# A change to a kernel

A Trainium2 kernel in raw Bass. Each change is traced through the code before it is run; then its result is given, and at the end why.

## The inputs

From the reference program:

~~~python
D_MODEL = 1024
BATCH = 1
SEQ = 256
DEPTH = 2
GRID_W = 64
CTX_LEN = 256
N_MIXERS = 3
MOD_CHUNKS = 6
NORM_EPS = 1e-6
SGU_CHUNK = 128
SGU_WIDTH = 2 * D_MODEL
SGU_GROUPS = 8
SGU_GROUP_DIM = SGU_WIDTH // SGU_GROUPS
POOL_WINDOWS = (2, 4, 8, 16)
POOL_WIDTH = D_MODEL
POOL_GROUPS = len(POOL_WINDOWS)
POOL_GROUP_DIM = POOL_WIDTH // POOL_GROUPS
HEAD_DIM = 128
N_Q_HEADS = D_MODEL // HEAD_DIM
N_KV_HEADS = 2
Q_PER_KV = N_Q_HEADS // N_KV_HEADS
AXIS_DIM = HEAD_DIM // 2
ROPE_THETA = 10000.0
ATTN_BLOCK = 128
PEER_HEADS = 8
PEER_KEYS = 128
PEER_EXPERTS = PEER_KEYS * PEER_KEYS
PEER_TOPK = 16
PEER_QDIM = 256
PEER_HALF = PEER_QDIM // 2
PEER_CHUNK = 128
kernel_name = 'hybrid_diffusion_sgu_pool_gqa_peer'
_drawn_inputs = setup_inputs
def setup_inputs(seed: int = 0) -> dict:
    key = jax.random.key(seed)
    ks = iter(jax.random.split(key, 32))
    def nrm(shape, scale):
        return jax.random.normal(next(ks), shape, jnp.float32) * scale
    d = D_MODEL
    n_sgu = len(range(0, DEPTH, N_MIXERS))
    n_pool = len(range(1, DEPTH, N_MIXERS))
    n_attn = len(range(2, DEPTH, N_MIXERS))
    qkv_w = (N_Q_HEADS + 2 * N_KV_HEADS) * HEAD_DIM
    return {
        'x': nrm((BATCH, SEQ, d), 1.0),
        'c': nrm((BATCH, d), 1.0),
        'ctx': nrm((BATCH, CTX_LEN, d), 1.0),
        'c_ctx': nrm((d,), 1.0),
        'ada_w': nrm((DEPTH, d, MOD_CHUNKS * d), 0.5 * d ** -0.5),
        'ada_b': nrm((DEPTH, MOD_CHUNKS * d), 0.02),
        'norm1_g': 1.0 + nrm((DEPTH, d), 0.05),
        'norm2_g': 1.0 + nrm((DEPTH, d), 0.05),
        'sgu_w_in': nrm((n_sgu, d, 2 * SGU_WIDTH), d ** -0.5),
        'sgu_v_gain': 1.0 + nrm((n_sgu, SGU_WIDTH), 0.05),
        'sgu_w_s': nrm((n_sgu, SGU_GROUPS, SGU_CHUNK, SGU_CHUNK), SGU_CHUNK ** -0.5),
        'sgu_b_s': 1.0 + nrm((n_sgu, SGU_GROUPS, SGU_CHUNK), 0.05),
        'sgu_w_out': nrm((n_sgu, SGU_WIDTH, d), SGU_WIDTH ** -0.5),
        'pool_w_in': nrm((n_pool, d, POOL_WIDTH), d ** -0.5),
        'pool_w_grp': nrm((n_pool, POOL_GROUPS, POOL_GROUP_DIM, POOL_GROUP_DIM), POOL_GROUP_DIM ** -0.5),
        'pool_scale': 1.0 + nrm((n_pool, POOL_WIDTH), 0.05),
        'pool_w_out': nrm((n_pool, POOL_WIDTH, d), POOL_WIDTH ** -0.5),
        'attn_w_qkv': nrm((n_attn, d, qkv_w), d ** -0.5),
        'attn_q_gain': 1.0 + nrm((n_attn, HEAD_DIM), 0.05),
        'attn_k_gain': 1.0 + nrm((n_attn, HEAD_DIM), 0.05),
        'attn_w_o': nrm((n_attn, N_Q_HEADS * HEAD_DIM, d), (N_Q_HEADS * HEAD_DIM) ** -0.5),
        'peer_w_q': nrm((DEPTH, d, PEER_HEADS * PEER_QDIM), d ** -0.5),
        'peer_k1': nrm((DEPTH, PEER_HEADS, PEER_KEYS, PEER_HALF), PEER_HALF ** -0.5),
        'peer_k2': nrm((DEPTH, PEER_HEADS, PEER_KEYS, PEER_HALF), PEER_HALF ** -0.5),
        'peer_u': nrm((DEPTH, PEER_EXPERTS, d), d ** -0.5),
        'peer_v': nrm((DEPTH, PEER_EXPERTS, d), PEER_HEADS ** -0.5),
        'final_gain': 1.0 + nrm((d,), 0.05),
    }
def setup_inputs(seed=0):
    import zlib
    import numpy as np
    out = dict(_drawn_inputs(seed))
    spreads = {}
    factors = {'norm2_g': 2.966, 'sgu_v_gain': 4.01, 'sgu_b_s': 4.168, 'pool_scale': 4.04}
    for name, (base, spread) in spreads.items():
        noise = np.random.default_rng([zlib.crc32(name.encode()), seed]).standard_normal(out[name].shape)
        drawn = base * np.exp(spread * noise) if base else spread * noise
        out[name] = __import__('jax').numpy.asarray(drawn.astype(out[name].dtype))
    for name, factor in factors.items():
        out[name] = (out[name] * factor).astype(out[name].dtype)
    return out
~~~

## The kernel

This version passes the check below. Parts that the changes do not touch are left out, as marked.

~~~python
from contextlib import ExitStack
import concourse.bass as bass
import numpy as np
from concourse import mybir
P = 128
D = 1024
KT = D // P
T = 256
TT = T // P
LAYERS = 2
CHUNKS = 6
EPS = 1e-6
SGU_W = 2048
SGU_FT = SGU_W // P
# ... lines 15 to 18 left out
HK = HEADS * TOPK
PG = 4
PAD = 8
EXP_TILES = KEYS
RAW = 4
BANKS = 4
HALF = 512
# ... lines 26 to 29 left out
POOL_ORDER = [6, 7, 4, 5, 2, 3, 0, 1]
STREAM = [("w_v", 0, 16), ("w_u", 0, 16), ("w_out", 0, 16), ("w_q", 0, 16), ("u", 0, EXP_TILES), ("v", 0, EXP_TILES),
          ("p_in", 1, 8), ("p_out", 1, 8), ("w_q", 1, 16), ("u", 1, EXP_TILES), ("v", 1, EXP_TILES)]
BASE = {}
TOTAL = 0
for _name, _layer, _tiles in STREAM:
    BASE[_name, _layer] = TOTAL
    TOTAL += _tiles
def build(nc, xt_d, c_d, ada_d, adab_d, n1_d, n2_d, fg_d, w_in_d, vg_d, ws_d, bs_d, w_out_d, p_in_d, p_grp_d,
# ... lines 39 to 44 left out
    for layer in range(LAYERS):
# ... lines 46 to 49 left out
    with ctx:
        def sb(name, shape, dt=fp32, at=None):
            return (at or ctx).enter_context(nc.sbuf_tensor(name, shape, dt))
        def sem(name):
            return ctx.enter_context(nc.semaphore(name))
        XT = sb("XT", [P, KT, T])
        with ExitStack() as one:
            raw = [sb(f"raw{s}", [P, KT * P], at=one) for s in range(RAW)]
        wL = [sb(f"wL{s}", [P, KT * P], f32r) for s in range(RAW)]
        wH = [sb(f"wH{s}", [P, KT * P], f32r) for s in range(RAW)]
# ... lines 60 to 63 left out
        hH, hL = hX[:, :, 0, :], hX[:, :, 1, :]
# ... lines 65 to 85 left out
        ps = sb("ps", [P, KT])
# ... lines 87 to 89 left out
        mean_w = sb("mean_w", [P, P])
        ident = sb("ident", [P, P])
# ... lines 92 to 101 left out
        with ExitStack() as mix:
            UV = sb("UV", [P, 32, T], at=mix)
            gH = sb("gH", [P, SGU_FT, T], f32r, at=mix)
            gL = sb("gL", [P, SGU_FT, T], f32r, at=mix)
# ... lines 106 to 111 left out
            Z = sb("Z", [P, KT, PAD + T + PAD], at=mix)
# ... lines 113 to 117 left out
        with ExitStack() as ad:
# ... lines 119 to 122 left out
            acc_s = sb("acc_s", [P, 3, D], at=ad)
# ... lines 124 to 127 left out
        with ExitStack() as ad:
            ada_v = [sb(f"ada_v{x}", [P, D], at=ad) for x in range(4)]
            acc_v = sb("acc_v", [P, 5, D], at=ad)
        with ExitStack() as tk:
            sb("under_topk", [P, 80 * T], at=tk)
            S = sb("S", [P, TT, 2 * HEADS, KEYS], at=tk)
# ... lines 134 to 149 left out
        ring = [ctx.enter_context(nc.psum_tensor(f"ring{b}", [P, 512], fp32)) for b in range(BANKS)]
        O = [ctx.enter_context(nc.psum_tensor(f"O{b}", [P, 512], fp32)) for b in range(4)]
# ... lines 152 to 162 left out
        s_acc = sem("s_acc")
        s_modp = sem("s_modp")
# ... lines 165 to 167 left out
        s_l0 = sem("s_l0")
        s_l1 = sem("s_l1")
        s_low = sem("s_low")
        s_low_p = sem("s_low_p")
        s_pe = sem("s_pe")
        s_bank_a = sem("s_bank_a")
        s_bank_v = sem("s_bank_v")
# ... lines 175 to 177 left out
        s_std = sem("s_std")
        s_inv = sem("s_inv")
        s_rstd = sem("s_rstd")
        s_first_l = sem("s_first_l")
        s_first_r = sem("s_first_r")
        s_xn = sem("s_xn")
        s_hf = sem("s_hf")
        s_hH = sem("s_hH")
# ... lines 186 to 193 left out
        s_gf = sem("s_gf")
        s_gH = sem("s_gH")
        s_gL = sem("s_gL")
# ... lines 197 to 208 left out
        s_oc_a = sem("s_oc_a")
        s_oc_v = sem("s_oc_v")
        s_ot = sem("s_ot")
        s_pooled = sem("s_pooled")
        s_pg = sem("s_pg")
        s_late = sem("s_late")
        s_vstep = sem("s_vstep")
# ... lines 216 to 222 stand in the diff
            at = (layer * CHUNKS + chunk) * KT + j
            return mod[:, at:at + n]
        first_loads = [(csT[:, :], c_d), (adab[:, :], adab_d), (n1[:, :], n1_d)]
        small_loads = [(n2[:, :], n2_d), (fg[:, :], fg_d), (vg[:, :], vg_d), (ps[:, :], ps_d), (bs[:, :, :], bs_d),
                       (ws[:, :, :], ws_d)]
        FIRST, SMALL = 16 * len(first_loads), 16 * len(small_loads)
        NORMS = 2 * LAYERS + 1
        ADA_FRONT, ADA_U0, ADA_V0, ADA_U1 = 2 * KT, 5 * KT, 6 * KT, 11 * KT
        ADA_U = (ADA_U0, ADA_U1)
# ... lines 232 to 236 left out
        W_V, W_U, W_OUT = BASE["w_v", 0], BASE["w_u", 0], BASE["w_out", 0]
# ... lines 238 to 240 left out
        HALVES = (0, BASE["p_in", 1] - BASE["u", 0])
        BY_POOL = (BASE["u", 0], BASE["u", 1] - SEARCH)
        WHOLE = (BASE["u", 0] + SEARCH, BASE["u", 1] + SEARCH - (BASE["p_in", 1] - BASE["u", 0] - SEARCH))
        @block.sync
        def _(sp):
            def load(src, base, i, s, first=False):
                if not first:
                    sp.wait_ge(s_pe, 4 * i + (base + s - 3))
                tile = src[s] if first else src[ds(4 * i + s, 1)]
                sp.dma_start(raw[s % RAW][:, :], tile).then_inc(s_raw[s % RAW], 16)
            def load_ada(place, m):
                sp.wait_ge(s_acc, m - len(place) + 1)
                sp.dma_start(place[m % len(place)][:, :], ada_d[m]).then_inc(s_ada[m % 4], 16)
            def load_ada_v(x, k):
                sp.wait_ge(s_acc, KT * x + (ADA_V0 + k - 3))
# ... lines 256 to 258 left out
            for m in range(ADA_FRONT):
                sp.dma_start(ada_f[m][:, :], ada_d[(m + KT) % ADA_FRONT]).then_inc(s_front[m], 16)
# ... lines 261 to 280 left out
            for t in range(16):
                load(stream_dram["w_out", 0], W_OUT, t // 4, t % 4)
                if t in ADA_W_OUT:
                    if t == ADA_W_OUT[0]:
                        sp.wait_ge(s_gf, SGU_FT)
# ... lines 286 to 319 left out
        def _(pool):
            pool.memset(ident[:, :], 0.0).then_inc(s_const, 1)
            pool.memset(mean_w[:, :], 1.0 / D).then_inc(s_const, 1)
# ... lines 323 to 329 left out
            def low_second(base, i, s, n=1):
                pool.wait_ge(s_h, 4 * i + (base + s + 1))
                nc.gpsimd.tensor_tensor(wL[s % RAW][:, HALF:], raw[s % RAW][:, HALF:], wH[s % RAW][:, HALF:].bitcast(fp32),
                                        ALU.subtract).then_inc(s_l1, n)
            def front_low(s):
                pool.wait_ge(s_h, s + 1)
                nc.gpsimd.tensor_tensor(wL[s][:, 0:HALF], raw[s][:, 0:HALF], wH[s][:, 0:HALF].bitcast(fp32),
                                        ALU.subtract).then_inc(s_first_l, 1)
            pool.wait_ge(s_acc, ADA_FRONT)
            def low_whole(base, i, s):
                pool.wait_ge(s_h, 4 * i + (base + s + 1))
                nc.gpsimd.tensor_tensor(wL[s % RAW][:, :], raw[s % RAW][:, :], wH[s % RAW][:, :].bitcast(fp32),
                                        ALU.subtract).then_inc(s_low_p, 1)
            for layer in range(LAYERS):
# ... lines 344 to 355 left out
                if layer == 0:
                    pool.wait_ge(s_acc, ADA_U1)
                    pool.dma_start(UV[:, 0:8, :], p_grp_d).then_inc(s_late, 16)
                    pool.wait_ge(s_pe, BASE["v", 0] + 116)
# ... lines 360 to 362 left out
        def _(act):
            def split_high(base, i, s):
                act.wait_ge(s_raw[s % RAW], 16 * i + (base + s) // 4 * 16 + 16)
                nc.scalar.activation(wH[s % RAW][:, :], raw[s % RAW][:, :], ACT.Copy).then_inc(s_h, 1)
            def ahead(base, i, s):
                split_high(base, i, s + 3)
            def square(j):
                return nc.scalar.activation(sq[:, j, :], XT[:, j, :], ACT.Square).then_inc(s_sq, 1)
            def root(n):
                act.wait_ge(s_ms, n + 1)
                for tt in range(TT):
                    nc.scalar.activation(std[:, tt:tt + 1], O[tt][:, 0:1], ACT.Sqrt, bias=eps[:, :]).then_inc(s_std, 1)
            def norm(n):
# ... lines 376 to 380 left out
                if n < NORMS - 1:
                    for k in range(KT):
                        act.wait_ge(s_xn, KT * n + k + 1)
                        nc.scalar.activation(hH[:, k, :], sq[:, k, :], ACT.Identity,
                                             bias=modcol(n // 2, 3 * (n % 2), k, 1)).then_inc(s_hH, 1)
            def gated_high(f, count):
                act.wait_ge(s_gf, count)
                nc.scalar.activation(gH[:, f, :], UV[:, SGU_FT + f, :], ACT.Copy).then_inc(s_gH, 1)
            def warm():
                nc.scalar.activation(tick[:, 6:7], eps[:, :], ACT.Gelu)
            def warm_root():
                nc.scalar.activation(tick[:, 6:7], eps[:, :], ACT.Sqrt)
# ... lines 393 to 401 left out
            for layer in range(LAYERS):
                if layer == 0:
                    warm()
                    with act.Fori(0, 16 // 4) as i:
                        for s in range(4):
                            ahead(W_V, i, s)
                            act.wait_ge(s_pe, 4 * i + (W_V + s + 1))
                            nc.scalar.activation(UV[:, ds(4 * i + (SGU_FT + s), 1), :], ring[s][:, 0:T], ACT.Gelu)\
                                .then_inc(s_bank_a, 1)
                    for t in range(16):
                        ahead(W_U, t // 4, t % 4)
                        act.wait_ge(s_pe, W_U + t + 1)
                        nc.scalar.activation(UV[:, t, :], ring[t % 4][:, 0:T], ACT.Gelu).then_inc(s_bank_a, 1)
                        if t < 8:
                            c, f = t // 4, t % 4
                            act.wait_ge(s_vt, t + 1)
                            nc.scalar.activation(vtok[:, c, f * 512:f * 512 + 512], O[f][:, :], ACT.Copy)
                            nc.scalar.activation((sq, hf)[c][:, 2 * f:2 * f + 2, :].rearrange("p a b -> p (a b)"), O[f][:, :], ACT.Square,
                                                 accum_out=ssq[:, t:t + 1]).then_inc(s_vc, 1)
                        if t == 8:
                            act.wait_ge(s_ssq, 1)
                            nc.scalar.activation(vstd[:, :], ssum[:, :], ACT.Sqrt, bias=eps[:, :], scale=1.0 / SGU_W)\
                                .then_inc(s_vstd, 1)
                        if t > 10:
# ... lines 426 to 437 stand in the diff
                    act.wait_ge(s_bank_v, 4 + KT)
# ... lines 439 to 449 stand in the diff
                        if j:
                            act.wait_ge(s_bank_v, 4 + 16 + j)
                            square(j - 1)
                    act.wait_ge(s_bank_v, 4 + 16 + KT)
                    square(KT - 1)
                norm(2 * layer + 1)
                with act.Fori(0, 16 // 4) as i:
                    for s in range(4):
                        ahead(BASE["w_q", layer], i, s)
                        act.wait_ge(s_pe, 4 * i + (BASE["w_q", layer] + s + 1))
                        nc.scalar.activation(UV[:, ds(4 * i + s, 1), :], ring[s][:, 0:T], ACT.Copy)\
                            .then_inc(s_bank_a, 1)
                def experts(lo, hi):
                    with act.Fori(lo // 4, hi // 4) as i:
                        for s in range(4):
                            ahead(BASE["u", layer], i, s)
                            act.wait_ge(s_pe, 4 * i + (BASE["u", layer] + s + 1))
                            nc.scalar.activation(R[:, ds(4 * i + s, 1), :], ring[s][:, 0:T], ACT.Gelu)\
                                .then_inc(s_bank_a, 1)
# ... lines 469 to 474 left out
                def gelu(i, s):
                    row = R[:, ds(4 * i + (BAND + s), 1), :]
                    nc.scalar.activation(row, row, ACT.Gelu).then_inc(s_bank_a, 1)
                def wide_experts(lo, hi):
                    with act.Fori(lo // 4, hi // 4) as i:
                        for s in range(4):
# ... lines 481 to 485 left out
                            act.wait_ge(s_pe, 4 * i + (BASE["u", layer] + BAND + s + 1))
# ... lines 487 to 492 left out
                act.wait_ge(s_acc, ADA_U[layer] + KT)
                wide_experts(104 - BAND, BAND - 4)
                def split_gated(i, s, first=False):
                    if not first:
                        act.wait_ge(s_pe, 4 * i + (BASE["v", layer] + s - 3))
                    nc.scalar.activation(gateH[s % 4][:, :], R[:, ds(4 * i + s, 1), :].rearrange("p a t -> p (a t)"),
                                         ACT.Copy).then_inc(s_gH2, 1)
                last = BAND // 4 - 1
                for s in range(4):
# ... lines 502 to 508 left out
                    act.wait_ge(s_pe, BASE["u", layer] + BAND + 4 * last + s + 1)
                    nc.scalar.activation(R[:, BAND + 4 * last + s, :], ring[s][:, T:2 * T], ACT.Copy).then_inc(s_hl, 1)
# ... lines 511 to 536 left out
                for tt in range(TT):
                    nc.scalar.activation(otok[:, tt, 0:512], O[2 * tt][:, :], ACT.Copy).then_inc(s_oc_a, 1)
                act.wait_ge(s_pe, base + EXP_TILES)
                nc.scalar.activation(otok[:, 1, 512:1024], O[3][:, :], ACT.Copy).then_inc(s_oc_a, 1)
# ... lines 541 to 545 left out
        def _(dve):
            steps = [0]
            def step(ins):
                steps[0] += 1
                ins.then_inc(s_vstep, 1)
                return steps[0]
            def after(n):
                dve.wait_ge(s_vstep, n)
            def low_first(base, i, s, n=1):
                dve.wait_ge(s_h, 4 * i + (base + s + 1))
                nc.vector.tensor_tensor(wL[s % RAW][:, 0:HALF], raw[s % RAW][:, 0:HALF],
                                        wH[s % RAW][:, 0:HALF].bitcast(fp32), ALU.subtract).then_inc(s_l0, n)
            def front_rest(s):
                dve.wait_ge(s_h, s + 1)
                nc.vector.tensor_tensor(wL[s][:, HALF:], raw[s][:, HALF:], wH[s][:, HALF:].bitcast(fp32),
                                        ALU.subtract).then_inc(s_first_r, 1)
# ... lines 562 to 565 left out
            def ahead(base, i, s):
                low_first(base, i, s + 2)
# ... lines 568 to 590 left out
            def modulations(n, chunks, bank, norms):
                lo, hi = chunks[0] * KT, (chunks[-1] + 1) * KT
                dve.wait_ge(s_modp, n)
                last = step(nc.vector.tensor_tensor(mod[:, lo:hi], bank[:, 0:hi - lo], adab[:, lo:hi], ALU.add))
                after(last)
                for m in norms:
                    gain = (n1, n2)[m % 2]
                    last = step(nc.vector.scalar_tensor_tensor(gs[:, m, :], modcol(m // 2, 3 * (m % 2) + 1), 1.0,
                                                               gain[:, m // 2 * KT:m // 2 * KT + KT], ALU.add, ALU.mult))
                after(last)
                nc.vector.memset(tick[:, 0:1], 0.0).then_inc(s_mod, 1)
# ... lines 602 to 607 left out
            def low_h(n, k):
                dve.wait_ge(s_hH, KT * n + k + 1)
                nc.vector.scalar_tensor_tensor(hL[:, k, :], sq[:, k, :], modcol(n // 2, 3 * (n % 2), k, 1),
                                               hH[:, k, :].bitcast(fp32), ALU.add, ALU.subtract).then_inc(s_hin, 1)
            def norm(n):
# ... lines 613 to 616 left out
                if n == NORMS - 1:
                    for k in range(KT):
                        ins = nc.vector.scalar_tensor_tensor(hf[:, k, :], XT[:, k, :], fg[:, k:k + 1], O[2][:, 0:T], ALU.mult,
                                                             ALU.mult)
                        if k % 2:
                            ins.then_inc(s_hf, 1)
# ... lines 623 to 637 left out
            def window_ready(g):
# ... lines 639 to 642 left out
                half = float(1 << g)
# ... lines 644 to 648 left out
            nc.vector.memset(tick[:, 1:2], 0.0).then_inc(s_bank_v, 4)
            nc.vector.memset(tick[:, 2:3], 0.0).then_inc(s_bank_a, 4)
# ... lines 651 to 671 left out
            for layer in range(LAYERS):
                if layer == 0:
# ... lines 674 to 679 left out
                    def gate_tile(f):
                        dve.wait_ge(s_mixed, f + 1)
                        g = f // (SGU_FT // SGU_G)
                        nc.vector.scalar_tensor_tensor(
                            hf[:, f % 8, :].rearrange("p (c t) -> p c t", c=TT),
                            O[f % 4][:, 0:T].rearrange("p (c t) -> p c t", c=TT), vg[:, f:f + 1],
                            bs[:, g:g + 1, :].to_broadcast([P, TT, P]), ALU.mult, ALU.add).then_inc(s_sv, 1)
                    def gate_by(f):
                        dve.wait_ge(s_sv, f + 1)
                        dve.wait_ge(s_bank_a, 4 + SGU_FT + f + 1)
                        nc.vector.tensor_tensor(UV[:, SGU_FT + f, :], hf[:, f % 8, :], UV[:, f, :], ALU.mult)\
                            .then_inc(s_gf, 1)
                    def gated_low(f):
                        dve.wait_ge(s_gH, f + 1)
                        nc.vector.tensor_tensor(gL[:, f, :], UV[:, SGU_FT + f, :], gH[:, f, :].bitcast(fp32),
                                                ALU.subtract).then_inc(s_gL, 1)
                    for t in range(16):
# ... lines 697 to 704 left out
                        if t == 8:
                            dve.wait_ge(s_vstd, 1)
                            after(step(nc.vector.reciprocal(ssum[:, :], vstd[:, :])))
                            for c in range(TT):
                                nc.vector.tensor_scalar(vtok[:, c, :], vtok[:, c, :], ssum[:, c:c + 1], None, ALU.mult)\
                                    .then_inc(s_vn, 1)
                        if t == 10:
                            dve.wait_ge(s_small, SMALL)
                            modulations(3, (2, 3), O[3], ())
# ... lines 714 to 717 left out
                            gate_by(f)
                            gate_by(f + 1)
                        if t > 11:
                            gated_low(2 * (t - 12))
                            gated_low(2 * (t - 12) + 1)
                    for f in range(12, SGU_FT):
                        gate_tile(f)
# ... lines 725 to 734 stand in the diff
                        dve.wait_ge(s_pe, W_OUT + 4 * (j // 2) + 3 + j % 2)
                        residual(0, 2, j, ring[j % 4]).then_inc(s_bank_v, 1)
                    low_first(W_OUT, 4, 2)
                else:
# ... lines 739 to 766 stand in the diff
                                                           ALU.add)))
                        lo, hi, cur = 1, W - 1, 0
                        for m in range(1, g + 1):
                            r = 1 << (m - 1)
                            lo, hi = lo + r, hi - r
                            after(step(nc.vector.tensor_tensor(lev[1 - cur][:, :, lo:hi], lev[cur][:, :, lo - r:hi - r],
# ... lines 773 to 793 stand in the diff
                        dve.wait_ge(s_pe, base + j + 1)
                        residual(1, 2, j, ring[j % 4]).then_inc(s_bank_v, 1)
                    low_first(base, 2, 2)
                norm(2 * layer + 1)
                def top16(values, out_v, out_i):
                    after(step(nc.vector.max(out_v[:, 0:8], values)))
                    a = step(nc.vector.max_index(out_i[:, 0:8], out_v[:, 0:8], values))
                    after(a)
                    after(step(nc.vector.match_replace(values, out_v[:, 0:8], values, -3.0e38)))
                    after(step(nc.vector.max(out_v[:, 8:16], values)))
                    return step(nc.vector.max_index(out_i[:, 8:16], out_v[:, 8:16], values))
# ... lines 805 to 821 left out
                def topk_step(n):
# ... lines 823 to 836 left out
                    elif n == 39:
# ... lines 838 to 842 left out
                        nc.vector.tensor_tensor(ex[:, :, :, :].rearrange("p t h k -> p (t h) k"), b,
                                                b[:, :, 0:1].to_broadcast([P, TT * HEADS, TOPK]),
                                                ALU.subtract).then_inc(s_diff, 1)
# ... lines 846 to 852 left out
                    elif n < 65:
                        group, part = (n - 41) // 3, (n - 41) % 3
                        tt, side, hh = group // 4, group // 2 % 2, group % 2
                        half = HK // 2
# ... lines 857 to 890 left out
                def times_gates(i, x, band):
                    dve.wait_ge(s_eq, 2 * i + ((2 * layer + band) * NGRP + x + 1))
                    gates = selG[:, ds(2 * GRP * i + GRP * x, GRP), :, :]
                    nc.vector.tensor_tensor(
                        oneA[x][:, :, :, :].rearrange("p t g (n two) -> p t g n two", two=2),
                        oneE[:, :, None, :].to_broadcast([P, GRP, 3, BAND]).rearrange("p t g (n two) -> p t g n two", two=2),
                        gates[:, :, :, None, :].to_broadcast([P, GRP, 3, BAND // 2, 2]), ALU.mult).then_inc(s_one, 1)
                def multiply(i, x, band):
                    dve.wait_ge(s_grid, 2 * i + ((2 * layer + band) * NGRP + x + 1))
                    r = R[:, band * BAND:(band + 1) * BAND, ds(2 * GRP * i + GRP * x, GRP)]
                    nc.vector.tensor_tensor(r, (O, ring)[band][x][:, :].rearrange("p (t n) -> p n t", t=GRP), r,
                                            ALU.mult).then_inc(s_gated, 1)
# ... lines 903 to 939 left out
                dve.wait_ge(s_bank_a, 4 + ACT_EVACS + ACT_PER_LAYER * layer + 16 + BAND)
                def low_gated(i, s):
                    dve.wait_ge(s_gH2, 4 * i + (layer * EXP_TILES + s + 1))
                    gated = ds(4 * i + s, 1)
                    nc.vector.tensor_tensor(gateL[s % 4][:, :],
                                            R[:, gated, :].rearrange("p a t -> p (a t)"),
                                            gateH[s % 4][:, :].bitcast(fp32), ALU.subtract).then_inc(s_gL2, 1)
                def whole_sum(i, s):
                    dve.wait_ge(s_hl, 4 * i + (layer * BAND + s + 1))
                    row = R[:, ds(4 * i + (BAND + s), 1), :].rearrange("p a t -> p (a t)")
                    nc.vector.tensor_tensor(row, ring[s % 4][:, 0:T], row, ALU.add).then_inc(s_sum, 1)
# ... lines 951 to 986 left out
                dve.wait_ge(s_bank_a, 4 + ACT_EVACS + ACT_PER_LAYER * (layer + 1))
# ... lines 988 to 1023 left out
                dve.wait_ge(s_pe, base + EXP_TILES)
                nc.vector.tensor_copy(otok[:, 0, 512:1024], O[1][:, :]).then_inc(s_oc_v, 1)
                for j in range(KT):
                    if j % 2 == 0:
                        dve.wait_ge(s_ot, layer * 4 + j // 2 + 1)
                    residual(layer, 5, j, ring[j // 2], j % 2).then_inc(s_res, 1)
# ... lines 1030 to 1033 left out
        def _(pe):
            mm = nc.tensor.matmul
            def tile_product(base, i, s, bank, xH, xL, k0=0, first=True, last=True, pairs=None, whole=None, by_pool=None):
                if whole is not None:
                    pe.wait_ge(s_low, 4 * i + (base - WHOLE[whole] + s + 1))
                if by_pool is not None:
                    pe.wait_ge(s_low_p, 4 * i + (base - BY_POOL[by_pool] + s + 1))
                for k in range(KT):
                    if whole is None and by_pool is None and k % 4 == 0:
                        pe.wait_ge((s_l0, s_l1)[k // 4], 4 * i + (base - HALVES[base >= BASE["p_in", 1]] + s + 1))
                    if pairs and k % 2 == 0:
                        pe.wait_ge(pairs[0], pairs[1] + pairs[2] * (k // 2 + 1))
                    a, b = wH[s % RAW][:, k * P:k * P + P], wL[s % RAW][:, k * P:k * P + P]
                    mm(bank[:, 0:T], a, xH[:, k0 + k, :], start=(first and k == 0), stop=False)
                    mm(bank[:, 0:T], a, xL[:, k0 + k, :], start=False, stop=False)
# ... lines 1049 to 1069 stand in the diff
                with pe.Fori(lo // 4, (tiles if hi is None else hi) // 4) as i:
                    for s in range(4):
                        pe.wait_ge(emptied, 4 * i + (before + s + 1))
                        tile_product(base, i, s, ring[s], hH, hL, **made)
            def mean(n, j):
                pe.wait_ge(s_sq, KT * n + j + 1)
                for tt in range(TT):
                    ins = mm(O[tt][:, 0:1], sq[:, j, tt * P:tt * P + P], mean_w[:, 0:1], start=(j == 0), stop=(j == KT - 1))
                if j == KT - 1:
                    ins.then_inc(s_ms, 1)
            def spread(n):
                pe.wait_ge(s_inv, n + 1)
                for tt in range(TT):
# ... lines 1083 to 1095 stand in the diff
                if f >= 4:
                    pe.wait_ge(s_sv, f - 3)
                for c in range(TT):
                    ins = mm(O[f % 4][:, c * P:c * P + P], vtok[:, c, f * P:f * P + P],
                             ws[:, f // (SGU_FT // SGU_G), :], start=True, stop=True)
                ins.then_inc(s_mixed, 1)
            def group_product(n):
                f = POOL_ORDER[n]
# ... lines 1104 to 1111 stand in the diff
                    ins = mm(pool_bank(n)[:, 0:T], wg[:, at:at + P], vtok[:, 0, k * T:k * T + T],
                             start=(kk == 0), stop=(kk == 1))
                ins.then_inc(s_pg, 1)
            def scores(layer, j):
                pe.wait_ge(s_bank_a, 4 + ACT_EVACS + ACT_PER_LAYER * layer + j + 1)
                b = j // 4
                if b > 1 and j % 4 == 0:
                    pe.wait_ge(s_scc, 8 * layer + 2 * (b - 1))
                for tt in range(TT):
                    ins = mm(score_bank(b, tt)[:, j % 4 * P:j % 4 * P + P], UV[:, j, tt * P:tt * P + P],
                             keys[:, j % 2, j // 2, :], start=True, stop=True)
# ... lines 1123 to 1133 stand in the diff
                    for t in (2, 3):
                        pe.wait_ge(s_bank_a, t + 1)
                        tile_product(W_V, 0, t, ring[t], hH, hL)
                    stage("w_v", 0, s_bank_a, 0, lo=4)
                    for t in range(16):
                        pe.wait_ge(s_bank_a, 16 + t + 1)
                        tile_product(W_U, t // 4, t % 4, ring[t % 4], hH, hL)
                        if t < 8:
                            c, f = t // 4, t % 4
                            if t == 0:
                                pe.wait_ge(s_bank_a, 4 + 16)
                            if t >= 4:
                                pe.wait_ge(s_vc, t - 3)
                            for q in range(4):
                                ins = nc.tensor.transpose(O[f][:, q * P:q * P + P],
                                                          UV[:, SGU_FT + 4 * f + q, c * P:c * P + P], ident[:, :])
# ... lines 1150 to 1165 stand in the diff
                        if kk == 0:
                            pe.wait_ge(s_bank_v, j + 1)
                        tile_product(W_OUT, i, s, ring[j % 4], gH, gL, KT * kk, first=(kk == 0), last=(kk == 1),
                                     pairs=(s_gL, KT * kk, 2) if t in (0, 2) else None)
                        if kk and i:
                            mean(1, j - 2)
                    pe.wait_ge(s_sv, SGU_FT)
                    modulations(acc_s, 2, 3, ADA_U0, O[3])
                else:
                    first_tiles(BASE["p_in", 1], 2, s_bank_v, KT, 3)
                    for j in range(2, KT):
# ... lines 1177 to 1189 stand in the diff
                        pe.wait_ge(s_bank_v, 2 * KT + j + 1)
                        tile_product(BASE["p_out", 1], j // 4, j % 4, ring[j % 4], gH, gL,
                                     pairs=(s_gL, SGU_FT, 2) if j == 0 else None)
                        if j > 1:
                            mean(3, j - 2)
                if layer == 0:
# ... lines 1196 to 1203 stand in the diff
                        first_tiles(BASE["w_q", layer], n, s_bank_a, before - 16, 3)
                    elif 2 < t < 16:
                        pe.wait_ge(s_bank_a, before - 16 + t + 1)
                        tile_product(BASE["w_q", layer], t // 4, t % 4, ring[t % 4], hH, hL)
                    elif t > 15:
                        pe.wait_ge(s_bank_a, before - 16 + t + 1)
                        tile_product(BASE["u", layer], 0, t - 16, ring[t % 4], hH, hL, by_pool=layer)
                    if 2 < t < 19:
                        scores(layer, t - 3)
                def grids(i, x, band):
                    pe.wait_ge(s_one, 2 * i + ((2 * layer + band) * NGRP + x + 1))
                    for t in range(GRP):
                        grid = (O, ring)[band][x][:, t * BAND:(t + 1) * BAND]
                        for part in range(3):
                            ins = mm(grid, oneB[x][:, t, :], oneA[x][:, t, part, :], start=(part == 0), stop=(part == 2))
                    ins.then_inc(s_grid, 1)
                stage("u", layer, s_bank_a, before, 4, SEARCH, by_pool=layer)
                stage("u", layer, s_bank_a, before, SEARCH, 60, whole=layer)
                pe.wait_ge(s_sel, layer + 1)
                for a in range(3):
                    for tt in range(TT):
                        ins = nc.tensor.transpose(O[a][:, tt * P:tt * P + P], sel[:, a, tt, :], ident[:, :])
                ins.then_inc(s_selT, 1)
# ... lines 1227 to 1234 left out
                def wide_product(base, i, s, bank):
                    pe.wait_ge(s_low, 4 * i + (base - WHOLE[layer] + s + 1))
                    for k in range(KT):
                        mm(bank[:, :], wH[s][:, k * P:k * P + P], hX[:, k, :, :].rearrange("p two t -> p (two t)"),
                           start=(k == 0), stop=False)
                        ins = mm(bank[:, 0:T], wL[s][:, k * P:k * P + P], hH[:, k, :], start=False, stop=(k == KT - 1))
                    ins.then_inc(s_pe, 1)
                def banded(i, first=False, last=False):
                    for s in range(4):
                        if first:
                            pe.wait_ge(s_bank_a, before + BAND + s + 1)
# ... lines 1246 to 1257 left out
                def values(i, s, first=False, last=False):
                    pe.wait_ge(s_gL2, 4 * i + (layer * EXP_TILES + s + 1))
                    pe.wait_ge(s_low, 4 * i + (base - WHOLE[layer] + s + 1))
                    for half in range(2):
                        high = wH[s][:, half * HALF:half * HALF + HALF]
                        low = wL[s][:, half * HALF:half * HALF + HALF]
                        for tt in range(TT):
# ... lines 1265 to 1269 left out
                            ins = mm(o[:, :], b, high, start=False, stop=last)
                        if last and half == 0:
                            ins.then_inc(s_half, 1)
                    ins.then_inc(s_pe, 1)
                for s in range(4):
                    values(0, s, first=(s == 0))
                    if s == 1:
                        pe.wait_ge(s_bank_a, 4 + ACT_EVACS + ACT_PER_LAYER * (layer + 1))
# ... lines 1278 to 1286 left out
                    for s in range(4):
                        values(i, s)
                for s in range(4):
                    values(31, s, last=(s == 3))
                    if s == 2:
                        pe.wait_ge(s_gated, 2 * NGRP * (layer + 1))
                        if layer == 0:
# ... lines 1294 to 1299 stand in the diff
                    if j == 4:
                        pe.wait_ge(s_oc_a, (TT + 1) * (layer + 1))
                        pe.wait_ge(s_oc_v, layer + 1)
                    for tt in range(TT):
                        ins = nc.tensor.transpose(ring[j // 2][:, (j % 2) * T + tt * P:(j % 2) * T + tt * P + P],
                                                  otok[:, tt, j * P:j * P + P], ident[:, :])
                    if j % 2:
# ... lines 1307 to 1313 stand in the diff
    return np.ascontiguousarray(w.reshape(n // P * n_in, P, KT * P))
def kernel(**inputs):
    import concourse.bacc as bacc
    from concourse.bass_utils import run_bass_kernel_spmd
    a = {k: np.asarray(v) for k, v in inputs.items()}
    def cols(w):
        return np.ascontiguousarray(w.reshape(-1, P).T)
# ... lines 1321 to 1335 left out
        "p_in": tiles_of(a["pool_w_in"][0], 1)[POOL_ORDER],
# ... lines 1337 to 1354 left out
~~~

## The check

Each version is built for the chip and then run in the instruction-level simulator with its race detector on. The run must end, and the outputs must be finite and agree with the reference within bounds. A version can fail by a data race, a semaphore race, a deadlock, NaN or inf, wrong values, a read of memory that it has not written, or a refusal by the build. The simulator fills memory that was never written with NaN and refuses most reads of bytes that still belong to an earlier tile.

## Change 1, to the kernel above

~~~diff
--- before.py
+++ after.py
@@ -216,7 +216,7 @@
         s_out = sem("s_out")
         block = ctx.enter_context(nc.Block())
         def pool_bank(n):
-            return O[n % 4]
+            return (O[0], O[1], O[2], O[3], ring[2], ring[3], O[0], O[1])[n]
         def score_bank(b, tt):
             return O[2 * (b % 2) + tt]
         def modcol(layer, chunk, j=0, n=KT):
@@ -426,12 +426,16 @@
                             for f in (2 * (t - 11), 2 * (t - 11) + 1):
                                 gated_high(f, f + 1)
                     for f in range(10, SGU_FT):
+                        if f == 14:
+                            ahead(W_OUT, 0, 0)
                         gated_high(f, f + 1)
                     act.wait_ge(s_small, SMALL)
-                    warm_root()
                     for j in range(KT):
                         for kk in range(2):
-                            ahead(W_OUT, j // 2, 2 * (j % 2) + kk)
+                            if j or kk:
+                                ahead(W_OUT, j // 2, 2 * (j % 2) + kk)
+                            if j == 0 and kk:
+                                warm_root()
                         if j:
                             act.wait_ge(s_bank_v, 4 + j)
                             square(j - 1)
@@ -439,11 +443,22 @@
                     square(KT - 1)
                 else:
                     base = BASE["p_in", 1]
+                    def pooled_high(n):
+                        act.wait_ge(s_pg, n + 1)
+                        f = POOL_ORDER[n]
+                        nc.scalar.activation(gH[:, n, :], pool_bank(n)[:, 0:T], ACT.Copy, scale=ps[:, f:f + 1])\
+                            .then_inc(s_gH, 1)
                     for j in range(KT):
                         ahead(base, j // 4, j % 4)
+                        act.wait_ge(s_pe, base + j + 1)
+                        nc.scalar.activation(Z[:, POOL_ORDER[j], PAD:PAD + T], ring[j % 4][:, 0:T], ACT.Copy)\
+                            .then_inc(s_bank_v, 1)
+                        if j > 5:
+                            pooled_high(2 * (j - 6))
+                            pooled_high(2 * (j - 6) + 1)
+                    for n in range(4, KT):
+                        pooled_high(n)
                     warm_root()
-                    for f in range(KT):
-                        gated_high(f, SGU_FT + f + 1)
                     base = BASE["p_out", 1]
                     for j in range(KT):
                         ahead(base, j // 4, j % 4)
@@ -725,10 +740,13 @@
                         gate_by(f)
                         gated_low(f - 4)
                     for f in range(12, SGU_FT):
+                        if f == 13:
+                            ahead(W_OUT, 0, 0)
                         gated_low(f)
                     for j in range(KT):
                         for s in range(2):
-                            ahead(W_OUT, j // 2, 2 * (j % 2) + s)
+                            if j or s:
+                                ahead(W_OUT, j // 2, 2 * (j % 2) + s)
                             if 2 * j + s - 1 in ADA_W_OUT:
                                 ada_tile(ada_o, acc_s, 2, m)
                                 m += 1
@@ -739,28 +757,16 @@
                     base = BASE["p_in", 1]
                     W = PAD + T + PAD
                     step(nc.vector.memset(Z[:, :, 0:PAD], 0.0))
-                    step(nc.vector.memset(Z[:, :, PAD + T:], 0.0))
+                    after(step(nc.vector.memset(Z[:, :, PAD + T:], 0.0)))
                     lev = [hf[:, :, :].rearrange("p a b -> p (a b)")[:, a * 2 * W:(a + 1) * 2 * W]
                            .rearrange("p (c w) -> p c w", c=2) for a in range(2)]
-                    def pooled_full(n):
-                        dve.wait_ge(s_pg, n + 1)
-                        nc.vector.tensor_scalar(UV[:, SGU_FT + n, :], pool_bank(n)[:, 0:T],
-                                                ps[:, POOL_ORDER[n]:POOL_ORDER[n] + 1], None, ALU.mult).then_inc(s_gf, 1)
                     def pooled_low(n):
                         dve.wait_ge(s_gH, SGU_FT + n + 1)
-                        nc.vector.tensor_tensor(gL[:, n, :], UV[:, SGU_FT + n, :], gH[:, n, :].bitcast(fp32),
-                                                ALU.subtract).then_inc(s_gL, 1)
-                    for j in range(KT):
-                        if j:
-                            ahead(base, j // 4, j % 4)
-                        f = POOL_ORDER[j]
-                        g = f // 2
-                        dve.wait_ge(s_pe, base + j + 1)
-                        nc.vector.tensor_copy(Z[:, f, PAD:PAD + T], ring[j % 4][:, 0:T]).then_inc(s_bank_v, 1)
-                        if j == 4:
-                            modulations(7, (8, 9, 10), O[3], (3,))
-                        if j % 2 == 0:
-                            continue
+                        f = POOL_ORDER[n]
+                        nc.vector.scalar_tensor_tensor(gL[:, n, :], pool_bank(n)[:, 0:T], ps[:, f:f + 1],
+                                                       gH[:, n, :].bitcast(fp32), ALU.mult, ALU.subtract).then_inc(s_gL, 1)
+                    def pool(j):
+                        g = POOL_ORDER[j] // 2
                         dve.wait_ge(s_bank_v, 4 + KT + j + 1)
                         z2 = Z[:, 2 * g:2 * g + 2, :]
                         after(step(nc.vector.tensor_tensor(lev[0][:, :, 1:W - 1], z2[:, :, 0:W - 2], z2[:, :, 1:W - 1],
@@ -773,21 +779,20 @@
                                                                lev[cur][:, :, lo + r:hi + r], ALU.add)))
                             cur = 1 - cur
                         pooled = vtok[:, 0, 2 * g * T:(2 * g + 2) * T].rearrange("p (c t) -> p c t", c=2)
-                        after(steps[0])
                         after(step(nc.vector.tensor_tensor(pooled, lev[cur][:, :, PAD:PAD + T],
                                                            window(3 + g)[:, None, :].to_broadcast([P, 2, T]), ALU.mult)))
                         nc.vector.tensor_tensor(pooled, pooled, z2[:, :, PAD:PAD + T], ALU.subtract).then_inc(s_pooled, 1)
-                        if j > 4:
-                            pooled_full(j - 5)
-                            pooled_full(j - 4)
-                        if j > 6:
-                            pooled_low(0)
-                            pooled_low(1)
-                    for n in range(4, KT):
-                        pooled_full(n)
-                        pooled_low(n - 2)
-                    pooled_low(KT - 2)
-                    pooled_low(KT - 1)
+                    for j in range(1, KT):
+                        ahead(base, j // 4, j % 4)
+                        if j == 4:
+                            modulations(7, (8, 9, 10), O[3], (3,))
+                        if j in (3, 5, 7):
+                            pool(j - 2)
+                    pooled_low(0)
+                    pooled_low(1)
+                    pool(KT - 1)
+                    for n in range(2, KT):
+                        pooled_low(n)
                     base = BASE["p_out", 1]
                     for j in range(KT):
                         ahead(base, j // 4, j % 4)
@@ -1049,21 +1054,39 @@
                     ins = mm(bank[:, 0:T], b, xH[:, k0 + k, :], start=False, stop=(last and k == KT - 1))
                 ins.then_inc(s_pe, 1)
             def first_tiles(base, n, emptied, before, count):
+                def high(t, k):
+                    mm(ring[t][:, 0:T], wH[t][:, k * P:k * P + P], hH[:, k, :], start=(k == 0), stop=False)
+                    mm(ring[t][:, 0:T], wL[t][:, k * P:k * P + P], hH[:, k, :], start=False, stop=False)
+                def low(t, k):
+                    ins = mm(ring[t][:, 0:T], wH[t][:, k * P:k * P + P], hL[:, k, :], start=False, stop=(k == KT - 1))
+                    if k == KT - 1:
+                        ins.then_inc(s_pe, 1)
+                def weights(half, tiles):
+                    if n == 0:
+                        pe.wait_ge((s_first_l, s_first_r)[half], 2)
+                    else:
+                        pe.wait_ge((s_l0, s_l1)[half], base - HALVES[base >= BASE["p_in", 1]] + tiles)
                 for t in range(count):
                     pe.wait_ge(emptied, before + t + 1)
                 for k in range(KT):
-                    if k % 4 == 0 and n == 0:
-                        pe.wait_ge((s_first_l, s_first_r)[k // 4], 2)
-                    elif k % 4 == 0:
-                        pe.wait_ge((s_l0, s_l1)[k // 4], base - HALVES[base >= BASE["p_in", 1]] + count)
+                    if k % 4 == 0:
+                        weights(k // 4, 2)
+                    pe.wait_ge(s_hH, KT * n + k + 1)
+                    for t in range(2):
+                        high(t, k)
+                    if count > 2 and k > 3:
+                        if k == 4:
+                            weights(0, 3)
+                        high(2, k - 4)
+                        low(2, k - 4)
                     pe.wait_ge(s_hin, KT * n + k + 1)
-                    for t in range(count):
-                        a, b = wH[t][:, k * P:k * P + P], wL[t][:, k * P:k * P + P]
-                        mm(ring[t][:, 0:T], a, hH[:, k, :], start=(k == 0), stop=False)
-                        mm(ring[t][:, 0:T], a, hL[:, k, :], start=False, stop=False)
-                        ins = mm(ring[t][:, 0:T], b, hH[:, k, :], start=False, stop=(k == KT - 1))
-                        if k == KT - 1:
-                            ins.then_inc(s_pe, 1)
+                    for t in range(2):
+                        low(t, k)
+                if count > 2:
+                    weights(1, 3)
+                    for k in range(4, KT):
+                        high(2, k)
+                        low(2, k)
             def stage(name, layer, emptied, before, lo=0, hi=None, **made):
                 base = BASE[name, layer]
                 tiles = {n: t for n, l, t in STREAM}[name]
@@ -1083,13 +1106,17 @@
                     ins = mm(O[2][:, tt * P:tt * P + P], inv[:, tt:tt + 1].to_broadcast([P, P]), ident[:, :],
                              start=True, stop=True)
                 ins.then_inc(s_rstd, 1)
-            def modulations(sums, lo, hi, summed, bank):
+            def keep_clock(n, bank=None):
+                for _ in range(n):
+                    mm((ring[3] if bank is None else bank)[:, 0:P], mean_w[:, :], ident[:, :], start=True, stop=True)
+            def modulations(sums, lo, hi, summed, bank, signal=True):
                 pe.wait_ge(s_acc, summed)
                 for x in range(lo, hi):
                     for j in range(KT):
                         at = KT * (x - lo) + j
                         ins = mm(bank[:, at:at + 1], sums[:, x, j * P:j * P + P], ones[:, :], start=True, stop=True)
-                ins.then_inc(s_modp, 1)
+                if signal:
+                    ins.then_inc(s_modp, 1)
             def mix_tile(f):
                 if f == 0:
                     pe.wait_ge(s_vn, TT)
@@ -1104,8 +1131,10 @@
                 pe.wait_ge(s_pooled, n // 2 + 1)
                 if n == 3:
                     pe.wait_ge(s_mod, 7)
-                if n >= 4:
-                    pe.wait_ge(s_gf, SGU_FT + n - 3)
+                if n in (4, 5):
+                    pe.wait_ge(s_bank_v, 4 + KT + n + 3)
+                if n > 5:
+                    pe.wait_ge(s_gL, SGU_FT + n - 5)
                 wg = UV[:, 0:8, :].rearrange("p a b -> p (a b)")
                 for kk in range(2):
                     at, k = (2 * f + kk) * P, f // 2 * 2 + kk
@@ -1123,11 +1152,18 @@
                     if j % 4 == 3:
                         ins.then_inc(s_sc, 1)
             pe.wait_ge(s_const, 6)
+            pe.wait_ge(s_acc, 4)
+            keep_clock(12)
             modulations(acc_f, 0, 1, KT, O[3])
             for j in range(KT):
                 mean(0, j)
+            keep_clock(6)
+            pe.wait_ge(s_acc, ADA_FRONT - 3)
+            keep_clock(5)
             spread(0)
+            keep_clock(2)
             modulations(acc_f, 1, 2, ADA_FRONT, O[3][:, KT:])
+            keep_clock(4)
             for layer in range(LAYERS):
                 if layer == 0:
                     first_tiles(W_V, 0, s_bank_a, 0, 2)
@@ -1150,16 +1186,19 @@
                             ins.then_inc(s_vt, 1)
                         if t == 9:
                             pe.wait_ge(s_vc, 8)
-                            modulations(acc_s, 0, 2, ADA_FRONT + 2 * KT, O[3])
+                            modulations(acc_s, 0, 1, ADA_FRONT + 2 * KT, O[3], signal=False)
                         if t == 10:
+                            modulations(acc_s, 1, 2, ADA_FRONT + 2 * KT, O[3][:, KT:])
                             pe.wait_ge(s_small, SMALL)
                         if t == 11:
                             pe.wait_ge(s_mod, 3)
                         if t > 9:
                             mix_tile(2 * (t - 10))
                             mix_tile(2 * (t - 10) + 1)
+                    pe.wait_ge(s_bank_a, 4 + 16 + 14)
                     for f in range(12, SGU_FT):
                         mix_tile(f)
+                        keep_clock(1, ring[1])
                     for t in range(2 * KT):
                         i, s = t // 4, t % 4
                         j, kk = 2 * i + s % 2, s // 2
@@ -1177,13 +1216,13 @@
                         if j > 2:
                             pe.wait_ge(s_bank_v, KT + j + 1)
                             tile_product(BASE["p_in", 1], j // 4, j % 4, ring[j % 4], hH, hL)
-                        if j == 3:
-                            modulations(acc_v, 2, 5, ADA_U1, O[3])
-                        if j == 4:
+                        if j < 5:
+                            modulations(acc_v, j, j + 1, ADA_U1, O[3][:, KT * (j - 2):], signal=(j == 4))
+                        if j == 5:
                             pe.wait_ge(s_late, 48)
-                        if j > 3 and j % 2 == 0:
-                            group_product(j - 4)
-                            group_product(j - 3)
+                        if j in (5, 6):
+                            group_product(2 * (j - 5))
+                            group_product(2 * (j - 5) + 1)
                     for n in range(4, KT):
                         group_product(n)
                     for j in range(KT):
@@ -1196,8 +1235,11 @@
                     pe.wait_ge(s_keys, 32)
                 n = 2 * layer + 1
                 mean(n, KT - 2)
+                keep_clock(3, ring[1])
                 mean(n, KT - 1)
+                keep_clock(3)
                 spread(n)
+                keep_clock(5)
                 before = ACT_EVACS + ACT_PER_LAYER * layer + 16
                 for t in range(20):
                     if t == 0:
@@ -1294,6 +1336,7 @@
                             modulations(acc_v, 0, 2, ADA_U1, ring[3])
                 if layer == 0:
                     pe.wait_ge(s_mod, 6)
+                    keep_clock(4, ring[3])
                 for j in range(KT):
                     if j == 0:
                         pe.wait_ge(s_oc_a, (TT + 1) * layer + TT)
@@ -1307,7 +1350,10 @@
                         ins.then_inc(s_ot, 1)
                 for j in range(KT):
                     mean(2 * layer + 2, j)
+                keep_clock(3)
                 spread(2 * layer + 2)
+                if layer == 0:
+                    keep_clock(5)
 def tiles_of(w, n_in):
     n = w.shape[-1]
     w = w.reshape(n_in, KT, P, n // P, P).transpose(3, 0, 2, 1, 4)
~~~

### Trace

1. Diff in order.
   - `pool_bank`: n=4,5 move to `ring[2]`, `ring[3]`; 6,7 go to `O[0]`, `O[1]`.
   - ACT layer 0: `ahead(W_OUT,0,0)` moves to f==14; `warm_root` moves later.
   - ACT layer 1: copies p_in banks into `Z` (`s_bank_v`), and `pooled_high` reads the pool bank into `gH`.
   - DVE layer 0: `ahead(W_OUT,0,0)` moves to f==13.
   - DVE layer 1: `pooled_full` and the Z copies go; `pooled_low` reads PSUM; `pool(j)` is called at new places; one `after` goes.
   - PE `first_tiles`: reordered, with waits on `s_hH`.
   - PE: `keep_clock` writes `ring[3]` or `ring[1]`; `modulations` gains `signal`.
   - PE `group_product`: new waits.
   - PE main: keep_clock calls, split modulations, p_in schedule.

2. `ahead(W_OUT,0,0)` on ACT is `split_high` of tile W_OUT+3, whose load waits `s_pe` >= W_OUT, so all of W_U. W_U's last tile needs `s_bank_a` 32, ACT's t=11, long issued. Could SP stop at `sp.wait_ge(s_gf, SGU_FT)` first? ADA_W_OUT is not printed; even if it came early, `s_gf` 16 needs only DVE's `gate_by(15)`, with `gated_low(11)` before it needing `s_gH` 12, which ACT gave at f=11. No cycle.
   DVE's call is `low_first` of W_OUT+2, waiting `s_h` W_OUT+3, given by ACT's `ahead` at t=15. The order of `s_l0` increments is unchanged.

3. `first_tiles`, n=1: k=0 waits two tiles' left halves, `s_hH` 9, then issues two highs; `s_hin` 9 gates the lows. At k=4, `weights(0,3)` precedes `high(2,0)` and `low(2,0)`, whose hH and hL column 0 were gated at k=0. At k=7 tiles 0 and 1 stop and raise `s_pe`; then `weights(1,3)` and tile 2's columns 4 to 7 follow. `start` is set only at k==0 of each bank, and three groups sit in three banks, so no group clears another's bits. `s_pe` order is 0, 1, 2. For n=0, count 2, the `s_first_l`/`s_first_r` waits are as before.

4. Does any `keep_clock` write a bank someone still reads?
   - Before W_V, `ring[3]` has no reader. `mean_w` and `ident` are covered by `s_const` 6.
   - In the f loop, `ring[1]` last held W_U t=13; `s_bank_a` 4+16+14=34 counts ACT evacuations 0 to 13. ACT's evacuation 13 needs no mix tile from 12 up.
   - `keep_clock(3, ring[1])` follows `mean(n,6)`, so square 6, which ACT issues after `s_bank_v` 4+7 (layer 1: 4+16+7). That covers residual 5 in `ring[1]`. Square 7 after 4+8 covers residual 7 in `ring[3]`.
   - `keep_clock(4, ring[3])` follows `s_mod` 6, when DVE has read the modulation sums there.
   - After `mean(2*layer+2, 7)`, squares of all tiles are done; their wait on the residuals is in ACT lines left out, but each square reads XT that the residual writes.
   Each printed use closes on a completion count.

5. `pe.wait_ge(s_acc, ADA_FRONT - 3)` now stands before `spread(0)`. If DVE applied norm 0 before its 13th front tile, PE and DVE would wait on each other. DVE lines 651 to 671 decide this and are left out. No printed line puts the norm before tile 13.

6. Split modulations. Layer 0: t=9 fills `O[3]` columns 0 to 7 after `s_vc` 8; t=10 fills 8 to 15 and signals. DVE waits `s_modp` 3 and reads 16 columns; `mix_tile(3)` comes at t=11 after `s_mod` 3. Layer 1: j=2,3,4 fill columns 0, 8, 16 with `s_acc` 88, already met by the earlier acc_v sums; DVE reads 24 columns after `s_modp` 7, and `group_product(3)` waits `s_mod` 7. Clearing bits at each start harms nothing, because each column is one finished product.

7. `s_bank_v` now rises from two engines. DVE gives 4+8=12, ACT gives 8, DVE gives 8 again. Can ACT's first overtake DVE's twelfth? ACT itself waited `4 + KT` in layer 0. Can DVE's p_out rises overtake ACT's? DVE's `pool(7)` waits 4+8+8=20 first. The counts are ordered.

8. Z writes by ACT: they follow `s_pe` base+j+1, and tile 0 follows `s_hin` 24 and `s_hH` 24, so DVE's layer 0 uses of overlaid memory precede. The pads are written by DVE, a disjoint range, and the new `after` orders both memsets before its reads. `pool(1)` waits 14 (copies 0, 1); `pool(7)` waits 20. The dropped `after(steps[0])` is redundant, since every `lev` write is wrapped in `after(step(...))`. The next pool's write to `lev[0]` follows an awaited multiply that read lev.

9. Schedule of layer 1. PE j=4 waits 13, ACT's copy 0. PE j=5 does groups 0, 1 with `s_pooled` 1 from DVE j=3. DVE j=4 waits `s_modp` 7, which PE reaches with tile 4's low from DVE j=2. PE j=6 needs `s_pooled` 2; DVE j=5 issues tile 7's low, then `pool(3)` on 16. ACT j=6 needs tile 6 and `s_pg` 2, both already issued. DVE j=7 needs `s_h` base+10, ACT's j=6 ahead, and 18. DVE then takes lows 0, 1 (`s_gH` 18) and `pool(7)`. Group 6 needs `s_pooled` 4 and `s_gL` 17. Everything advances.

10. Pool banks. Group 4 into `ring[2]` waits 19, copy 6, whose bank is 6%4=2; group 5 waits 20, copy 7 in `ring[3]`. Groups 6, 7 wait `s_gL` 17, 18, so O[0], O[1] were read by DVE, after ACT by `s_gH`. Could p_out j=2 overwrite `ring[2]` early, since its wait of 19 is already met? p_out j=0 stands ahead on PE with pairs up to `s_gL` 16+8=24, so every `pooled_low` is finished; by the Trainium skill's PSUM page matmuls start and complete in program order. The same 24 covers `mean(3)` in O[0], O[1].

11. Operands. `pooled_low` has one PSUM tensor, an SBUF `gH` and a [P,1] scalar: the skill's PSUM page allows one PSUM tensor input. `ps` on ACT is covered by ACT's `s_small` wait; its ScalarE page allows a [128,1] scale. Value: gH is product rounded to f32r, gL the remainder; their sum is the former value. `s_gf` no longer rises in layer 1; the printed waits on it there are gone.

12. Forecast: a pass. The riskiest new access is the reuse of `ring[2]`/`ring[3]` for pool groups against p_out, closed by the `s_gL` pairs up to 24. What remains open is the early `s_acc` 13 wait, on unseen DVE lines.

Verdict before the run: it passes the check (chance of passing: 83 in 100).

### Result

The version passed the check. It also gave the right result on a Trainium2 chip.

## Why change 1 passed

A near version failed with a data race:

~~~text
PsumBankConflict: PSUM bank conflict (core 0): Activation READ(O1) and the earlier PE WRITE(O1) both use PSUM bank 5, partitions 0-31, and nothing orders them: the earlier instruction is PE instruction #42 and engine Activation is only synchronized with PE instructions through #36.
Prior Instruction I-7300 :  PE Matmult out=[dt.float32@O1_set+128:[[512, 128], [1, 128]]] in=[dt.float32@ident_set:[[128, 128], [1, 128]], dt.float32@mean_w_set:[[128, 128], [1, 128]]] start_tensor_calc=True stop_tensor_calc=True tile_size=(128, 128) tile_position=(0, 0) 
[cut]
~~~

From that version to this one:

~~~diff
--- before.py
+++ after.py
@@ -1109,5 +1109,5 @@
             def keep_clock(n, bank=None):
                 for _ in range(n):
-                    mm((O[1] if bank is None else bank)[:, P:2 * P], mean_w[:, :], ident[:, :], start=True, stop=True)
+                    mm((ring[3] if bank is None else bank)[:, 0:P], mean_w[:, :], ident[:, :], start=True, stop=True)
             def modulations(sums, lo, hi, summed, bank, signal=True):
                 pe.wait_ge(s_acc, summed)
@@ -1236,5 +1236,5 @@
                 n = 2 * layer + 1
                 mean(n, KT - 2)
-                keep_clock(3)
+                keep_clock(3, ring[1])
                 mean(n, KT - 1)
                 keep_clock(3)
~~~

The likeliest break is where `keep_clock` writes. Its dummy products need a bank that no engine reads and no open sum occupies. The default is now `ring[3]`, which nothing reads before W_V.

The near version wrote `O[1][:, P:2 * P]`. PE's first products are `keep_clock(12)` (12), `modulations` (8) and `mean(0, j)` (8 × 2 = 16): 36. `keep_clock(6)` is then 37 to 42. The message gives exactly #42 as the write and #36 as ACT's last synchronised point. ACT's read is likely `root`, which takes `O[tt][:, 0:1]` after `s_ms`, raised by #36. The columns differ but the bank is the same; the message states the conflict by bank and partitions, and the PSUM page has the same rule.

The second hunk matters too. A default call between `mean(n, KT - 2)` and `mean(n, KT - 1)` used O[1] while that sum was open. By the PSUM page its `start=True` would clear the bits, and the last `mean` would overwrite the partial sum (not run). `ring[3]` could still be in use by residual 7 there, so `ring[1]` is named; square 6 waits `s_bank_v` 4+7 (layer 1: 4+16+7), past residual 5.

The trace in hindsight. The forecast was right. Step 4 decided it: `ring[3]` before W_V, `ring[1]` after square 6, `ring[3]` after square 7. Step 2 is false in "with `gated_low(11)` before it": the loop runs `gate_by(f)` then `gated_low(f - 4)`, so `gated_low(10)`, needing `s_gH` 11, precedes `gate_by(15)`; there is still no cycle. Step 4 also overreaches in "Each printed use closes on a completion count": the `keep_clock(3)` after `mean(2 * layer + 2, j)` rested on left-out ACT lines. Step 5 rested on left-out DVE lines for `s_acc` 13; the pass settles that doubt, since the run ended, and the step 4 one for the checker.

To carry over. When filler matmuls are added to keep TensorE busy, check for each call that its whole PSUM bank has neither a pending reader on another engine nor an open accumulation, whatever columns the filler writes.
